# A change to a kernel

A Trainium2 kernel in raw Bass. Each change is traced through the code before it is run; then its result is given, and at the end why.

## The inputs

From the reference program:

~~~python
D_MODEL = 1024
BATCH = 1
SEQ = 256
DEPTH = 2
CHUNK = 64
N_EVEN = (DEPTH + 1) // 2
N_ODD = DEPTH // 2
EPS = 1e-6
NEG_INF = -1e30
HEAD_DIM = 64
A_HEADS = 8
A_KV_HEADS = 2
A_GROUP = A_HEADS // A_KV_HEADS
A_WINDOW = 128
A_WIN_CHUNKS = A_WINDOW // CHUNK
B_HEADS = 8
B_LEFT_CHUNKS = 8
B_MAX_REL = 256
A_Q_W = A_HEADS * HEAD_DIM
A_KV_W = A_KV_HEADS * HEAD_DIM
B_W = B_HEADS * HEAD_DIM
IN_W = A_Q_W + 2 * A_KV_W + 3 * B_W
IN_SPLITS = [A_Q_W, A_Q_W + A_KV_W, A_Q_W + 2 * A_KV_W, A_Q_W + 2 * A_KV_W + B_W, A_Q_W + 2 * A_KV_W + 2 * B_W]
MIX_W = A_Q_W + B_W
C_HEADS = 16
C_Q_LORA = 384
C_KV_LORA = 256
C_NOPE = 64
C_ROPE = 32
C_QK = C_NOPE + C_ROPE
C_V = 64
ROPE_THETA = 10000.0
Q_BLOCK = 128
D_FF = 2816
N_EXPERTS = 8
TOP_K = 2
EXPERT_FF = 3584
kernel_name = "hybrid_chunk_causal_swa_u2_mla_moe"
~~~

The reference program's inputs, by name, type and shape:

~~~text
x: float32 [1, 256, 1024]
ev_attn_norm: float32 [1, 1024]
ev_w_in: float32 [1, 1024, 2304]
ev_a_q_norm: float32 [1, 64]
ev_a_k_norm: float32 [1, 64]
ev_a_sinks: float32 [1, 8]
ev_b_q_norm: float32 [1, 64]
ev_b_k_norm: float32 [1, 64]
ev_b_rel_bias: float32 [1, 8, 513]
ev_w_out: float32 [1, 1024, 1024]
ev_ffn_norm: float32 [1, 1024]
ev_w_gate: float32 [1, 1024, 2816]
ev_w_up: float32 [1, 1024, 2816]
ev_w_down: float32 [1, 2816, 1024]
od_attn_norm: float32 [1, 1024]
od_w_dq: float32 [1, 1024, 384]
od_q_a_norm: float32 [1, 384]
od_w_uq: float32 [1, 384, 1536]
od_w_dkv: float32 [1, 1024, 288]
od_kv_a_norm: float32 [1, 256]
od_w_ukv: float32 [1, 256, 2048]
od_q_norm: float32 [1, 96]
od_k_norm: float32 [1, 96]
od_w_o: float32 [1, 1024, 1024]
od_ffn_norm: float32 [1, 1024]
od_router: float32 [1, 1024, 8]
od_e_gate: float32 [1, 8, 1024, 3584]
od_e_up: float32 [1, 8, 1024, 3584]
od_e_down: float32 [1, 8, 3584, 1024]
~~~

## The kernel

This version passes the check below. Parts that the changes do not touch are left out, as marked.

~~~python
from contextlib import ExitStack
import numpy as np
import concourse.bass as bass
from concourse import mybir
ALU = mybir.AluOpType
ACT = mybir.ActivationFunctionType
AX = mybir.AxisListType
F32 = mybir.dt.float32
F32R = mybir.dt.float32r
I32 = mybir.dt.int32
U32 = mybir.dt.uint32
P = 128
D = 1024
KD = D // P
SEQ = 256
TB = SEQ // P
# ... lines 17 to 20 left out
HD = 64
# ... lines 22 to 28 left out
N_EXP = 8
E_FF = 3584
CAP = 128
CAP_N = 64
# ... lines 33 to 36 left out
NW = 512
# ... lines 38 to 49 left out
E_PIECE = RING * PIECE // E_RING
E_KIND = 8
# ... lines 52 to 59 left out
ROW_BANKS = (1, 3)
# ... lines 61 to 86 left out
C_ID, C_TRI, C_IOTA, C_DIST, C_MASK, C_ROT = 0, 128, 256, 384, 768, 1152
# ... lines 88 to 95 left out
G_ALL = G_CK + 1
# ... lines 97 to 113 left out
    for b, at, keys in ((0, 0, P), (1, P, 2 * P)):
# ... lines 115 to 131 left out
    def add(stage, src, nk, n, place, kind="", c=0):
# ... lines 133 to 148 left out
        for kind, name in (("gate", "w_gate"), ("up", "w_up")):
# ... lines 150 to 158 left out
    for j, (stage, src, nk, n) in enumerate(small):
# ... lines 160 to 163 left out
        at = [first + i for i, (c, _) in enumerate(O_ORDER) if c == j]
# ... lines 165 to 193 left out
    return sum(len(ended_banks(kind, m)) for m in range(n + 1))
# ... lines 195 to 198 left out
def trunk(nc, a, out):
# ... lines 200 to 212 left out
    with ExitStack() as ctx:
        def sb(name, shape, dt=F32):
            return ctx.enter_context(nc.sbuf_tensor(name, shape, dt))
        def sem(name):
            return ctx.enter_context(nc.semaphore(name))
        ring = sb("ring", [P, RING, PIECE])
        beside = sb("beside", [P, E_PIECE])
# ... lines 220 to 226 left out
        hT_hi = sb("hT_hi", [P, KD, SEQ], F32R)
        hT_lo = sb("hT_lo", [P, KD, SEQ], F32R)
        aT_hi = sb("aT_hi", [P, 5, SEQ], F32R)
        aT_lo = sb("aT_lo", [P, 5, SEQ], F32R)
        gs = flat[:, TB * D:TB * D + TB * NW].rearrange("p (t n) -> p t n", t=TB)
        act_t = sb("act_t", [P, TB, NW])
        y = flat[:, TB * D + TB * NW:]
        cst = sb("cst", [P, C_ALL])
        ones = sb("ones", [P, P])
        g_cols = sb("g_cols", [P, G_ALL])
# ... lines 237 to 250 left out
        ident = cst[:, C_ID:C_ID + P]
# ... lines 252 to 258 left out
        gsf = flat[:, TB * D:TB * D + TB * NW]
# ... lines 260 to 288 left out
        bank = [ctx.enter_context(nc.psum_tensor(f"bank{i}", [P, NW], F32)) for i in range(8)]
# ... lines 290 to 312 left out
        h_ready = sem("h_ready")
        first_gained = sem("first_gained")
# ... lines 315 to 387 left out
        def o_place(dst, g):
            m = g % HEADS0
            r = 64 * (m % 2)
            return dst[r:r + 64, m // 2, :]
# ... lines 392 to 406 left out
        def in_copy(i, t):
            n = lin[i]["n"]
            dst, src = dest["in"](t, i, n), bank[4 + 2 * (i % 2) + t][:, 0:n]
            if i == 0:
                dst = dst.rearrange("p (g two d) -> p two g d", two=2, d=HD)
                src = src.rearrange("p (two g d) -> p two g d", two=2, d=HD)
            return dst, src
# ... lines 414 to 425 left out
        def turns_after(p, q):
            if q != p["q0"] + 1:
                return None
            return 0 if p["kind"] == "gate" and p["c"] == 1 else \
                LAST_CHUNK if p["kind"] == "down" and p["c"] == LAST_CHUNK - 1 else None
# ... lines 431 to 447 left out
        idx_next, idx_cur, zero_u = (idx_t[:, i:i + 1] for i in range(3))
# ... lines 449 to 451 left out
        gate_cur, rinv_cur, seen_rows, seen_y = (gates[:, i:i + 1] for i in range(2, 6))
        oh = act_t
        e_hi_at = [w_hi[:, p, :].rearrange("p (a n) -> p a n", a=8) for p in range(SPLITS)]
        e_hi_at += [hT_hi[:, :, CAP:2 * CAP]]
        e_lo_at = [w_lo[:, p, :].rearrange("p (a n) -> p a n", a=8) for p in range(SPLITS)]
# ... lines 457 to 464 stand in the diff
        n_rowsT = flat[:, E_FF:E_FF + NW].rearrange("p (a n) -> p a n", a=4)
        ring_flat = ring[:, :, :].rearrange("p a b -> p (a b)")
        besides = [beside[:, :]] + [w_plain[:, m, 0:E_PIECE] for m in range(2)]
# ... lines 468 to 475 stand in the diff
        xT_halves = [part.rearrange("p (k s) -> p k s", k=KD // 2) for part in (gsf, y)]
        logits_done = sem("logits_done")
        router_ready = sem("router_ready")
# ... lines 479 to 486 left out
        cur_ready = sem("cur_ready")
# ... lines 488 to 498 left out
        n_silu = sem("n_silu")
        n_block = sem("n_block")
        n_hidden = sem("n_hidden")
# ... lines 502 to 514 stand in the diff
        FACTOR = {"in": (NORM, rinv_ready, 1), "dq": (NORM, rinv_ready, 3), "dkv": (NORM, rinv_ready, 3),
                  "uq": (2, lat_rinv, 1), "ukv": (64, lat_rinv, 2)}
        HEAD_SUMS0 = 5
        SPLIT_FIRST = {1: "ffn", 2: "dq"}
# ... lines 519 to 536 left out
        def per_step(s, even, more, unit=1):
            return upto(s, 2 * unit, unit * (more + (1 if even else 2)))
        def after_next(s):
            return s[0], s[1] + 1
        def narrow_arrived(s, even, i):
# ... lines 542 to 554 left out
        def _(sp):
            def load_rows(which):
                if which == "bias":
                    for dst, keys in ((bias0, P), (bias1, 2 * P)):
                        src = bass.AP(a["ev_b_rel_bias"].tensor, MAX_REL + 1 - P,
                                      [[1, P], [2 * MAX_REL + 1, B_HEADS], [1, keys]])
                        sp.dma_start(dst, src).then_inc(braw_loaded, 16)
# ... lines 562 to 573 left out
            for n, p in enumerate(pieces):
# ... lines 575 to 593 left out
                dst = ring[:, p["place"], 0:p["nk"] * p["n"]].rearrange("p (k n) -> p k n", k=p["nk"])
                sp.dma_start(dst, p["src"]).then_inc(arrived[p["place"]], 16)
            def load(e, i, dst, signal, cols=slice(0, E_PIECE)):
                kind, j = ("gate", "up", "down")[i // E_KIND], i % E_KIND
                if kind == "down":
                    src = a["od_e_down"][0, bass.ds(e, 1), :, :].rearrange("o (h p r) n -> p (o h) (r n)", h=2, p=P)
                    src = src[:, j // 4, j % 4 * E_PIECE + cols.start:j % 4 * E_PIECE + cols.stop]
                else:
                    src = a["od_e_" + kind][0, bass.ds(e, 1), j * P:(j + 1) * P, :].rearrange("o p n -> p (o n)")
                sp.dma_start(dst[:, cols], src).then_inc(signal, 16)
# ... lines 604 to 637 left out
            def load_tail(e):
                i, ends = E_PIECES - 1, (0, E_PIECE - 2 * D, E_PIECE - D, E_PIECE)
                for m, signal in enumerate((e_arrived[i % E_RING], *tail_arrived)):
                    load(e, i, e_ring(i), signal, slice(ends[m], ends[m + 1]))
            def load_narrow(s, final=False):
                at = slice(LAST_SLOT, LAST_SLOT + 1) if final else bass.ds(upto(s, 2, 1), 1)
# ... lines 644 to 653 left out
            def load_wide(s):
                e = sp.value_load(ids[0:1, bass.ds(upto(s, 2, 2), 1)], min_val=0, max_val=N_EXP - 1)
# ... lines 656 to 682 left out
        def experts_pe(pe, three, turn_norm):
# ... lines 684 to 687 left out
            def turn_late(t):
                pe.wait_ge(hT_hi_ready, 3 * KD + 2)
                pe.wait_ge(x_added, X_ADDS[3] - TB + t + 1)
                for k in range(KD // 2, KD):
                    at = (k - KD // 2) % (4 if t == 0 else 2) * P
                    b = 2 if t == 0 else (3, 0)[(k - KD // 2) // 2]
                    mm = pe.transpose(bank[b][:, at:at + P], xres[:, t, k * P:(k + 1) * P], ident)
                mm.then_inc(hT_turned, 1)
            def logits(t, ks):
                for k in ks:
                    at = (KD + k) * N_EXP
                    half, kk = divmod(k, KD // 2)
                    mm = pe.matmul(bank[4][:, t * P:(t + 1) * P], xT(half, kk, slice(t * P, (t + 1) * P)),
                                   cst[:, C_DIST + at:C_DIST + at + P], start=(k == 0), stop=(k == KD - 1))
                return mm
            first_half, last_half = range(KD // 2), range(KD // 2, KD)
# ... lines 704 to 707 left out
            pe.wait_ge(hT_hi_ready, 3 * KD + 3)
            logits(0, last_half)
            logits(1, first_half)
            pe.wait_ge(hT_hi_ready, 3 * KD + 4)
            pe.wait_ge(hT_lo_ready, 3 * KD + 1)
# ... lines 713 to 723 left out
            def first_rows():
                pe.wait_ge(first_gained, 1)
                pe.wait_ge(h_ready, 1)
                pe.wait_ge(first_hot, 1)
                for k in range(KD):
                    for t in range(TB):
                        mm = pe.matmul(bank[N_FIRST_BANKS[k // 4]][:, (k % 4) * CAP_N:(k % 4 + 1) * CAP_N],
                                       h[:, t, k * P:(k + 1) * P], oh[:, t, 0:CAP_N], start=(t == 0), stop=(t == 1))
                    if k % 4 == 3:
                        mm.then_inc(rows_turned, 1)
            def place(b=7):
# ... lines 735 to 748 stand in the diff
                return bank[b][:, :].rearrange("p (a n) -> p a n", a=4)
            def quarter(s, n):
                pe.wait_ge(lo_ready, upto(s, EQ, NQ + n + 1))
                for m, u in enumerate(units_at(n)):
                    wh, wl = (at[place_of(n)][:, 4 * m:4 * m + 4, :] for at in (e_hi_at, e_lo_at))
                    kind, k, b = unit_of(u)
                    if kind == "down":
                        half = slice(k % 8 * P, (k % 8 + 1) * P)
                        mm = three(out(D_BANK[b]), eT_hi[:, half], eT_lo[:, half], wh, wl, k == 0, k == 2 * HALF_K - 1)
                    else:
                        mm = three(out((G_BANK if kind == "gate" else U_BANK)[b]), hT_hi[:, k, 0:CAP], hT_lo[:, k, 0:CAP],
                                   wh, wl, k == 0, b in ended_banks(kind, n))
                mm.then_inc(quarter_used, 1)
            def wide(s):
                def turn(g):
                    pe.wait_ge(e_hidden, upto(s, E_UNITS, 4 if g < 3 else E_UNITS))
                    for b in range(4):
                        half, r = divmod(4 * g + b, HALF_K)
                        at = half * HALF_K * P
                        mm = pe.transpose(bank[T_BANK[g % 2]][:, b * P:(b + 1) * P],
                                          ye_act[:, at + r:at + HALF_K * P:HALF_K], ident)
# ... lines 770 to 772 left out
                for n in range(EQ):
                    if n in (0, 2):
                        pe.wait_ge(e_lo, upto(s, 2, n // 2 + 1))
                    if n == 3:
                        pe.wait_ge(gate_taken, per_step(s, False, 1))
                    if n == up0:
                        pe.wait_ge(idx_ready, per_step(s, False, 2))
# ... lines 780 to 786 left out
                    quarter(s, n)
                    if n >= down0 and (n - down0) % 4 == 1 and n + 4 < EQ:
                        turn((n - down0) // 4 + 1)
                    if n == 21:
# ... lines 791 to 798 stand in the diff
                def turn(g):
                    pe.wait_ge(n_hidden, upto(nth, 4, 2 if g == 0 else 4))
                    first, tiles = N_TURNS[g]
                    for b in range(tiles):
                        half, r = divmod(first + b, HALF_K // 2)
                        at = half * HALF_K * P // 2
                        mm = pe.transpose(bank[N_T_BANK[g % 2]][:, b * P:(b + 1) * P],
                                          n_act[:, at + r:at + HALF_K * P // 2:HALF_K // 2], ident)
                    mm.then_inc(n_turned, 1)
                def both(dst, n, left, rights, first, final):
                    for g in range(2):
                        mm = pe.matmul(dst[g * CAP_N:(g + 1) * CAP_N, 0:n], left, rights[g], start=first, stop=final)
                    return mm
                def here(i):
                    if is_beside(s, i):
                        pe.wait_ge(beside_arrived[i - E_RING], 16)
                    else:
                        pe.wait_ge(e_arrived[i % E_RING], narrow_arrived(s, even, i))
# ... lines 817 to 820 left out
                for i in range(2 * E_KIND):
# ... lines 822 to 825 left out
                    if i == E_KIND and opening(s):
                        pe.wait_ge(idx_ready, 1)
                    elif i == E_KIND:
                        pe.wait_ge(y_ready, per_step(s, even, 0))
                        pe.wait_ge(idx_ready, per_step(s, even, 1 if after == "nothing" else 2))
                    held = besides[i - E_RING] if is_beside(s, i) else e_ring(i)
                    w = held.rearrange("p (m g) -> p g m", g=2)
                    left = n_rowsT[:, k % 4, k // 4 * CAP_N:(k // 4 + 1) * CAP_N]
                    for b, (at, n) in enumerate(N_BLOCKS):
                        mm = both(bank[4 * up + b], n, left, [w[:, g, at:at + n] for g in range(2)], k == 0, k == KD - 1)
                        if k == KD - 1 and b < 3:
# ... lines 837 to 845 left out
                    if i == 5 and after == "wide":
                        pe.wait_ge(slot_ready, per_step(s, True, 2))
# ... lines 848 to 850 left out
                for k in range(2 * HALF_K):
# ... lines 852 to 854 left out
                    if after == "nothing" and k >= 2 * HALF_K - 2:
# ... lines 856 to 858 left out
                    left = n_actT[:, k // 2 * P + k % 2 * CAP_N:k // 2 * P + (k % 2 + 1) * CAP_N]
                    at = k * D
                    mm = both(bank[N_D_BANK], NW, left, [ring_flat[:, at + g * NW:at + (g + 1) * NW] for g in range(2)],
                              k == 0, k == 2 * HALF_K - 1)
                    if any((E_UNITS * (j + 1) - 1) // 2 == k for j in range(E_KIND)):
                        mm.then_inc(n_used, 1)
# ... lines 865 to 875 stand in the diff
                narrow((None, pair))
                wide((None, pair))
            pe.wait_ge(route_ready, 1)
            over = pe.value_load(ids[0:1, OVER_AT:OVER_AT + 1], min_val=0, max_val=OVER)
            with pe.Fori(0, over + (WIDES - 1 - PLAIN)) as u:
                narrow((u, PLAIN))
                wide((u, PLAIN))
            narrow((over + (WIDES - 1), 0))
            wide((over + (WIDES - 1), 0))
            narrow((over + WIDES, 0), "nothing")
        @block.tensor
        def _(pe):
            normed = {stage_pieces(s)[0]: n for n, s in enumerate(("in", "ffn", "dq"))}
            def three(dst, hi, lo, whi, wlo, first, final):
                pe.matmul(dst, hi, whi, start=first, stop=False)
                pe.matmul(dst, lo, whi, start=False, stop=False)
                return pe.matmul(dst, hi, wlo, start=False, stop=final)
            def product(q, dst, s_hi, s_lo, ks=None):
# ... lines 894 to 896 left out
                if n in normed:
                    pe.wait_ge(hT_lo_ready, KD * normed[n] + k0 + kn)
                for k in ks or range(k0, k0 + kn):
                    for o in range(0, p["n"], NW):
                        for t in range(TB):
                            m = min(NW, p["n"] - o)
                            at = (k - k0) * p["n"] + o
                            mm = three(dst(t, o // NW)[:, 0:m], s_hi(k, t), s_lo(k, t),
# ... lines 905 to 911 left out
            def flags(p, k):
                if p["kind"] == "rows":
                    return k == 0 and p["c"] == 0, k == p["nk"] - 1 and p["c"] == 1
                if p["kind"] != "down":
                    return k == 0, k == p["nk"] - 1
                lastc = max(x["c"] for x in pieces if x["kind"] == "down")
# ... lines 918 to 922 left out
            def turn_norm(n, banks=range(4)):
                for b in banks:
# ... lines 925 to 928 left out
                    for kk in range(2):
                        for t in range(TB):
                            k = 2 * b + kk
                            at = kk * SEQ + t * P
                            mm = pe.transpose(norm_bank(n, b)[:, at:at + P], xres[:, t, k * P:(k + 1) * P], ident)
                    mm.then_inc(hT_turned, 1)
            def turn_latents(ks, src, of):
                pe.wait_ge(copied_act, of["na"])
                pe.wait_ge(copied_dve, of["nd"])
                for k in ks:
                    for t in range(TB):
                        mm = pe.transpose(lat_at(k)[:, t * P:(t + 1) * P],
                                          src[:, t, (k - ks[0]) * P:(k - ks[0] + 1) * P], ident)
# ... lines 942 to 950 left out
            def o_last_quarter():
# ... lines 952 to 957 left out
                for t in range(TB):
                    for k in (k0, k0 + 1):
                        at = (k - k0) * NW
                        rows = slice(t * P, (t + 1) * P)
                        mm = three(o_bank(j, t)[:, :], hT_hi[:, k, rows], hT_lo[:, k, rows],
# ... lines 963 to 996 left out
            def heads0():
                def turn(u, dst):
                    for t in range(TB):
                        mm = pe.transpose(dst[:, t * P:(t + 1) * P], q_pair(u, t), ident)
                    if turns_k(u):
                        for t in range(TB):
                            mm = pe.transpose(dst[:, SEQ + t * P:SEQ + (t + 1) * P], k_pair(u, t), ident)
# ... lines 1004 to 1009 left out
                for i in range(STEPS0):
# ... lines 1011 to 1038 left out
                    if 0 <= n < HEADS0:
# ... lines 1040 to 1043 left out
                        for m in range(3):
                            mm = pe.transpose(bank[0][:, m * P:(m + 1) * P], pn[:, n % 2, m * P:(m + 1) * P], ident)
# ... lines 1046 to 1059 left out
            def attention(g0, g1):
                for i in range(g0, g1 + 5):
                    if i < g1:
# ... lines 1063 to 1065 left out
                        for j, src in enumerate((qs(0), qs(1), ks(0), ks(1))):
                            mm = pe.transpose(bank[i % 2][0:w, j * P:(j + 1) * P], src, ident)
# ... lines 1068 to 1085 left out
                    if g0 <= j < g1:
# ... lines 1087 to 1089 left out
                        for m in range(3):
                            mm = pe.transpose(bank[6][:, m * P:(m + 1) * P],
                                              pn[:, j % 2, m * P:(m + 1) * P], ident)
# ... lines 1093 to 1107 left out
            def ffn():
                chunks = max(pieces[n]["c"] for n in stage_pieces("ffn")) + 1
                width = [min(NW, D_FF - c * NW) for c in range(chunks)]
                def turn(c):
                    pe.wait_ge(hidden_ready, c + 1)
                    for b in range(width[c] // P):
                        for t in range(TB):
                            at = (b % 2) * SEQ + t * P
                            mm = pe.transpose(bank[2 * (c % 2) + b // 2][:, at:at + P],
                                              act_t[:, t, b * P:(b + 1) * P], ident)
                    mm.then_inc(hidden_turned, 1)
                for n in stage_pieces("ffn"):
                    p = pieces[n]
                    c = p["c"]
                    if p["kind"] == "gate" and c >= 2:
                        pe.wait_ge(hidden_ready, c)
                    if p["kind"] == "up" and c >= 1:
                        pe.wait_ge(aT_lo_ready, c)
                    if p["kind"] == "down":
# ... lines 1127 to 1129 left out
                    base = {"gate": gate_bank(c), "up": 2 - 2 * (c % 2), "down": 4}[p["kind"]]
                    for q in range(p["q0"], p["q1"]):
                        if p["kind"] == "down":
# ... lines 1133 to 1138 left out
                    if p["kind"] == "down" and c < chunks - 2:
# ... lines 1140 to 1147 left out
            pe.transpose(bank[7][:, 0:G_ALL], g_rows, ident[0:G_ALL, 0:G_ALL]).then_inc(gains_turned, 1)
# ... lines 1149 to 1175 left out
        def experts_act(act, link):
# ... lines 1177 to 1189 left out
            act.wait_ge(first_gained, 1)
            link(half_squares(0, 0))
            act.activation(ss[:, 2:2 + TB], ss[:, 0:TB], ACT.Identity, bias=eps[:, 0:1], scale=1.0 / D)
            act.wait_ge(hT_turned, 4 * 3 + 3)
            act.activation(xT(1, slice(0, KD // 2), slice(0, P)), bank[2][:, :].rearrange("p (a n) -> p a n", a=4),
# ... lines 1195 to 1198 left out
            link(half_squares(1, NORM))
            for t in range(TB):
                o = act.activation(rt[:, NORM + t:NORM + t + 1], ss[:, NORM + t:NORM + t + 1], ACT.Sqrt,
# ... lines 1202 to 1210 stand in the diff
                o = act.activation(route[:, 13, t:t + 1], route[:, 12, t:t + 1], ACT.Exp,
                                   scale=rinv[:, NORM + t:NORM + t + 1])
            o.then_inc(e_once, 1)
            def take_gathered(first, banks):
                for m in range(2):
                    act.wait_ge(rows_turned, first + m)
                    act.activation(hT_hi[:, 4 * m:4 * m + 4, 0:CAP],
                                   bank[banks[m]][:, :].rearrange("p (a n) -> p a n", a=4), ACT.Copy)\
                       .then_inc(e_hi, 1)
            act.activation(rt[:, 1:2], eps[:, 0:1], ACT.Silu)
            for m in range(2):
                act.wait_ge(rows_turned, m + 1)
                act.activation(n_rowsT[:, :, m * CAP_N:(m + 1) * CAP_N],
                               bank[N_FIRST_BANKS[m]][:, 0:4 * CAP_N].rearrange("p (a n) -> p a n", a=4), ACT.Copy)\
                   .then_inc(first_rows_half if m == 0 else n_rows, 1)
            act.wait_ge(idx_ready, 1)
            act.activation(cur_pair, next_pair, ACT.Copy).then_inc(gate_taken, 1)
            def take_half_rows(turned, src):
                act.wait_ge(rows_turned, turned)
# ... lines 1230 to 1236 left out
            def next_pair_taken(s, narrow):
                act.wait_ge(y_ready, per_step(s, narrow, 1))
                act.wait_ge(idx_ready, per_step(s, narrow, 2))
                act.activation(cur_pair, next_pair, ACT.Copy).then_inc(gate_taken, 1)
            def wide(s):
# ... lines 1242 to 1246 left out
                for n in range(EQ):
# ... lines 1248 to 1260 left out
                    if n == 73:
                        take_half_rows(per_step(s, False, 2, 2), bank[0])
                act.wait_ge(quarter_used, upto(s, EQ, NQ + EQ))
                act.wait_ge(gate_taken, per_step(s, False, 1))
                act.wait_ge(idx_taken, per_step(s, False, 1))
                for half in range(2):
                    o = act.activation(ye[:, half * NW:(half + 1) * NW], bank[D_BANK[half]][:, :], ACT.Copy,
# ... lines 1268 to 1270 left out
            def narrow(s, after="wide"):
                even = not opening(s)
                nth = after_next(s)
                act.wait_ge(gate_taken, per_step(s, even, 1))
# ... lines 1275 to 1286 left out
                if after == "wide":
                    take_gathered(per_step(s, True, 2, 2) - 1, ROW_BANKS)
                    for n in range(2):
                        split(s, n)
                elif after == "narrow":
                    take_half_rows(per_step(s, even, 2, 2), bank[ROW_BANKS[0]])
                act.wait_ge(n_used, upto(nth, E_PIECES, E_PIECES))
                act.wait_ge(gate_taken, per_step(s, even, 1))
                act.wait_ge(idx_taken, per_step(s, even, 1))
                act.activation(ye[:, 0:NW], bank[N_D_BANK][:, :], ACT.Copy, scale=gate_cur).then_inc(y_ready, 1)
                if after != "nothing":
                    next_pair_taken(s, even)
                if after == "wide":
                    for n in range(2, AHEAD):
                        split(s, n)
            narrow(FIRST, "narrow")
            for pair in range(PLAIN):
                narrow((None, pair))
                wide((None, pair))
            act.wait_ge(route_ready, 1)
            over = act.value_load(ids[0:1, OVER_AT:OVER_AT + 1], min_val=0, max_val=OVER)
            with act.Fori(0, over + (WIDES - 1 - PLAIN)) as u:
                narrow((u, PLAIN))
                wide((u, PLAIN))
            narrow((over + (WIDES - 1), 0))
            wide((over + (WIDES - 1), 0))
            narrow((over + WIDES, 0), "nothing")
        @block.scalar
        def _(act):
# ... lines 1316 to 1321 left out
            def split_to(q1):
                while split[0] < min(q1, NQ):
# ... lines 1324 to 1328 left out
                    elif n == 1 and q - p["q0"] < 3:
                        act.wait_ge(second_arrived[q - p["q0"]], 16)
                    elif n == 1:
                        act.wait_ge(arrived[p["place"]], 16)
                    elif k0 == 0:
# ... lines 1334 to 1341 left out
            def square_sums(n):
# ... lines 1343 to 1351 left out
                act.activation(rt[:, NORM:NORM + TB], ss[:, NORM:NORM + TB], ACT.Sqrt, bias=eps[:, 0:1],
                               scale=1.0 / D).then_inc(norm_sqrt, 1)
            def norm(n):
# ... lines 1355 to 1359 left out
                for k in range(KD):
# ... lines 1361 to 1368 left out
                    act.activation(hT_hi[:, k, :], bank[k // 2][:, (k % 2) * SEQ:(k % 2 + 1) * SEQ], ACT.Copy,
                                   scale=g_cols[:, G_FWD[n] + k:G_FWD[n] + k + 1]).then_inc(hT_hi_ready, 1)
# ... lines 1371 to 1390 left out
            def in_evict(i):
                act.wait_ge(quarter_used, pieces[i]["q1"])
                act.wait_ge(rinv_ready, 1)
                dst, src = in_copy(i, 0)
                act.activation(dst, src, ACT.Copy, scale=rinv[:, NORM:NORM + 1]).then_inc(copied_act, 1)
# ... lines 1396 to 1414 left out
            def heads0():
                act.wait_ge(rows_loaded, 48)
                for i in range(STEPS0):
                    for u in (0, 1) if i == 0 else ():
                        act.wait_ge(qk_turned, 2 * u + 2)
                        src = bank[2 * u]
                        o = act.activation(qT0[:, u, :], src[:, 0:SEQ], ACT.Copy, scale=g_cols[:, G_AQ:G_AQ + 1])
                        if turns_k(u):
                            o = act.activation(kT_of(u), src[:, SEQ:2 * SEQ], ACT.Copy,
                                               scale=g_cols[:, G_AK:G_AK + 1])
# ... lines 1425 to 1442 left out
                    if i in TURN_STEP:
# ... lines 1444 to 1448 left out
                        else:
                            act.activation(qT0[:, u % 2, :], bank[0][:, 0:SEQ], ACT.Copy,
                                           scale=g_cols[:, G_BQ:G_BQ + 1])
                            act.activation(kT_of(u), bank[0][:, SEQ:2 * SEQ], ACT.Copy,
                                           scale=g_cols[:, G_BK:G_BK + 1]).then_inc(qkT_ready, 2)
# ... lines 1454 to 1636 left out
        def rope(eng, v, turned, table, link):
            half = C_ROPE // 2
            n = v.shape[1]
# ... lines 1640 to 1649 left out
        def experts_dve(dve, projection, split_to, link):
            R = lambda i: route[:, i, :].rearrange("p (t e) -> p t e", e=N_EXP)
            def between(j):
                if j == 0:
# ... lines 1654 to 1656 left out
                    dve.tensor_tensor(by_k(router_gained), by_k(router),
                                      g_cols[:, G_FWD[3]:G_FWD[3] + KD].unsqueeze(2).to_broadcast([P, KD, N_EXP]),
# ... lines 1659 to 1662 left out
                    o.then_inc(first_gained, 1)
# ... lines 1664 to 1667 left out
            dve.tensor_reduce(lower, ident[:, CAP_N:], AX.X, ALU.add)
            below = cst[:, C_IOTA:C_IOTA + N_EXP].unsqueeze(1).to_broadcast([P, TB, N_EXP])
            link(dve.tensor_scalar(R(14), below, -float(N_EXP), None, ALU.add))
            wide = lambda v: v.unsqueeze(2).to_broadcast([P, TB, N_EXP])
            raw = bank[4][:, 0:TB * P].rearrange("p (t c) -> p t c", t=TB)[:, :, 0:N_EXP]
            dve.wait_ge(logits_done, 1)
            for n, (src, hot, top) in enumerate(((raw, 2, 10), (R(3), 4, 11))):
# ... lines 1675 to 1682 left out
                link(dve.tensor_tensor(R(hot), R(14), wide(first), ALU.is_equal))
# ... lines 1684 to 1692 left out
            iota = cst[:, C_IOTA:C_IOTA + CAP]
            dve.wait_ge(first_gained, 1)
            dve.wait_ge(h_ready, 1)
            dve.wait_ge(norm_sqrt, 4)
            for t in range(TB):
                o = dve.tensor_scalar(oh[:, t, 0:CAP].rearrange("p (b n) -> p b n", b=2),
                                      iota[:, 0:CAP_N].unsqueeze(1).to_broadcast([P, 2, CAP_N]),
# ... lines 1700 to 1711 left out
            def take_placed(b=7):
                dve.tensor_scalar(idx_next, bank[b][:, 0:1], NOBODY, None, ALU.add)
                dve.tensor_copy(next_pair, bank[b][:, 1:3]).then_inc(idx_ready, 1)
            def take_halves_placed(b=7):
                dve.tensor_scalar(idx_next, bank[b][:, 0:1], 2.0, lower, ALU.mult, ALU.add)
                dve.tensor_copy(next_pair, bank[b][:, 1:3]).then_inc(idx_ready, 1)
            def take_gathered(first, banks):
                for m in range(2):
                    dve.wait_ge(e_hi, first + m)
                    dve.tensor_tensor(hT_lo[:, 4 * m:4 * m + 4, 0:CAP],
                                      bank[banks[m]][:, :].rearrange("p (a n) -> p a n", a=4),
                                      hT_hi[:, 4 * m:4 * m + 4, 0:CAP].bitcast(F32), ALU.subtract).then_inc(e_lo, 1)
# ... lines 1724 to 1729 left out
            link(dve.tensor_scalar(narrow_by, rank, WIDES - 0.5, float(CAP - CAP_N), ALU.is_gt, ALU.mult))
            link(dve.tensor_tensor(cnt[:, 7, :], cnt[:, 0, :], narrow_by, ALU.add))
            link(dve.tensor_scalar(cnt[:, 1, :], cnt[:, 7, :], float(CAP) + 0.5, None, ALU.is_gt))
# ... lines 1733 to 1739 left out
            def next_cur(s, narrow, last=False):
                at = bass.ds(LAST_SLOT if last else upto(s, 2, 2 if narrow else 3), 1)
                dve.tensor_copy(pick_t[:, :, 1:2], gate_t[:, :, at])
                dve.tensor_copy(cur[:, :].unsqueeze(2), pos_t[:, :, at]).then_inc(cur_ready, 1)
                dve.wait_ge(cur_ready, per_step(s, narrow, 1))
            def placed_again(s, narrow):
                dve.wait_ge(placed, per_step(s, narrow, 2))
                dve.wait_ge(gate_taken, per_step(s, narrow, 1))
                dve.wait_ge(idx_taken, per_step(s, narrow, 1))
            def half_slot():
                for t in range(TB):
                    o = dve.tensor_scalar(oh[:, t, 0:CAP].rearrange("p (b n) -> p b n", b=2),
                                          iota[:, 0:CAP_N].unsqueeze(1).to_broadcast([P, 2, CAP_N]),
                                          cur[:, t:t + 1], None, ALU.is_equal)
                o.then_inc(slot_ready, 1)
            def full_slot():
                for t in range(TB):
                    o = dve.tensor_scalar(oh[:, t, 0:CAP], iota, cur[:, t:t + 1], None, ALU.is_equal)
                o.then_inc(slot_ready, 1)
            def wide(s, final=False):
# ... lines 1760 to 1788 left out
            def narrow(s, after="wide"):
                even = not opening(s)
                nth = after_next(s)
                if opening(s):
                    dve.wait_ge(sorted_ready, 1)
                elif s[0] is not None:
                    dve.wait_ge(spare_ready, 1)
                if after == "wide":
                    next_cur(s, True)
                    full_slot()
                    placed_again(s, True)
                    take_placed()
                elif after == "narrow":
                    next_cur(s, False)
                    half_slot()
                    placed_again(s, False)
# ... lines 1805 to 1813 left out
                if after == "wide":
                    take_gathered(upto(s, 2, 1), ROW_BANKS)
# ... lines 1816 to 1819 left out
            narrow(FIRST, "narrow")
            for pair in range(PLAIN):
                narrow((None, pair))
                wide((None, pair))
            dve.wait_ge(route_ready, 1)
            over = dve.value_load(ids[0:1, OVER_AT:OVER_AT + 1], min_val=0, max_val=OVER)
            with dve.Fori(0, over + (WIDES - 1 - PLAIN)) as u:
                narrow((u, PLAIN))
                wide((u, PLAIN))
            narrow((over + (WIDES - 1), 0))
            wide((over + (WIDES - 1), 0), final=True)
            narrow((over + WIDES, 0), "nothing")
        @block.vector
        def _(dve):
# ... lines 1834 to 1854 left out
            def norm(n):
                if n == 0:
                    dve.wait_ge(gains_turned, 1)
                    link(dve.tensor_copy(g_cols[:, :], bank[7][:, 0:G_ALL]))
                    dve.tensor_scalar(g_cols[:, G_AQ:G_AQ + 1], g_cols[:, G_AQ:G_AQ + 1], HD ** -0.5, None, ALU.mult)
                    dve.tensor_scalar(g_cols[:, G_BQ:G_BQ + 1], g_cols[:, G_BQ:G_BQ + 1], HD ** -0.5, None, ALU.mult)\
                       .then_inc(gain_cols_ready, 1)
                    dve.wait_ge(gain_cols_ready, 1)
                for k in range(KD):
# ... lines 1864 to 1867 left out
                    dve.wait_ge(hT_hi_ready, KD * n + 2 * (k // 2) + 2)
                    dve.scalar_tensor_tensor(hT_lo[:, k, :], bank[k // 2][:, (k % 2) * SEQ:(k % 2 + 1) * SEQ],
                                             g_cols[:, G_FWD[n] + k:G_FWD[n] + k + 1], hT_hi[:, k, :].bitcast(F32),
# ... lines 1871 to 1901 left out
            def in_evict(i):
                dve.wait_ge(quarter_used, pieces[i]["q1"])
                dst, src = in_copy(i, 1)
                dve.tensor_scalar(dst, src, rinv[:, NORM + 1:NORM + 2], None, ALU.mult).then_inc(copied_dve, 1)
# ... lines 1906 to 2066 left out
            def ffn():
                for n in stage_pieces("ffn"):
# ... lines 2069 to 2074 left out
                    if p["kind"] == "up":
# ... lines 2076 to 2082 left out
                    if p["kind"] == "down" and c < ffn_chunks - 2:
# ... lines 2084 to 2113 left out
            def lat_low(ks):
                for k in ks:
                    dve.wait_ge(lat_hi, (2, 2, 3, 5, 5)[k])
                    col = G_QA + k
                    dve.scalar_tensor_tensor(aT_lo[:, k, :], lat_at(k), g_cols[:, col:col + 1],
# ... lines 2119 to 2201 left out
        def _(pool):
# ... lines 2203 to 2235 left out
            def row_sum(dst, src, tmp):
                link(pool.tensor_tensor(tmp[:, :, 0:4], src[:, :, 0:4], src[:, :, 4:8], ALU.add))
                link(pool.tensor_tensor(tmp[:, :, 4:6], tmp[:, :, 0:2], tmp[:, :, 2:4], ALU.add))
                return pool.tensor_tensor(dst.unsqueeze(2), tmp[:, :, 4:5], tmp[:, :, 5:6], ALU.add)
# ... lines 2240 to 2262 left out
            pool.dma_start(acf[:, 0:D], a["od_ffn_norm"].to_broadcast([P, D])).then_inc(gain_row_loaded, 16)
            pool.dma_start(router.rearrange("p (k e) -> p k e", e=N_EXP),
                           a["od_router"][0].rearrange("(k p) e -> p k e", p=P)).then_inc(gain_row_loaded, 16)
            pool.wait_ge(gain_row_loaded, 32)
            for t in range(TB):
# ... lines 2268 to 2276 stand in the diff
            w1, w2 = route[:, 15, 0:TB], route[:, 15, TB:2 * TB]
            pool.memset(gate_t[:, :, N_EXP:], 0.0)
            pool.memset(pos_t[:, :, N_EXP:], -1.0)
# ... lines 2280 to 2282 left out
            pool.tensor_tensor(R(6), R(2), wide(w1), ALU.mult)
            link(pool.tensor_tensor(R(9), R(4), wide(w2), ALU.mult))
# ... lines 2285 to 2293 left out
            def by_slot(dst, src, nt):
# ... lines 2295 to 2301 left out
                return pool.tensor_tensor(dst.unsqueeze(3), v[:, :, :, 0:1], v[:, :, :, 1:2], ALU.add)
            link(by_slot(pos_t[:, :, 0:N_EXP], [R(8)[:, t, :] for t in range(TB)], TB))
            by_slot(gate_t[:, :, 0:N_EXP], [R(6)[:, t, :] for t in range(TB)], TB).then_inc(sorted_ready, 1)
            pool.wait_ge(sorted_ready, 1)
            pool.wait_ge(idx_ready, 1)
            pool.tensor_copy(idx_cur, idx_next).then_inc(idx_taken, 1)
            link(by_slot(ids_f[:, 0:N_EXP].unsqueeze(1), [iota_e], 1))
# ... lines 2309 to 2315 stand in the diff
                link(pool.memset(cnt[:, 2, :], 0.0))
                for e in range(1, N_EXP):
                    link(pool.tensor_tensor(cnt[:, 2, e:e + 1], cnt[:, 2, e - 1:e], cnt[:, 1, e - 1:e], ALU.add))
                at = 2 * WIDES + 1
# ... lines 2320 to 2322 left out
                for o in range(OVER):
# ... lines 2324 to 2331 left out
                    pool.tensor_scalar(pos_t[:, :, slot], pos_t[:, :, slot], -float(CAP), None, ALU.add)
                    link(pool.tensor_tensor(R(9), R(6), pick, ALU.mult))
                    link(row_sum(gate_t[:, :, slot], R(9), R(3)))
                    pool.tensor_copy(gate_t[:, :, slot + 1], gate_t[:, :, slot])
                    link(pool.tensor_tensor(cnt[:, 3, :], cnt[:, 3, :], cst[:, C_IOTA:C_IOTA + N_EXP], ALU.mult))
# ... lines 2337 to 2347 stand in the diff
                pool.indirect_dma_start(to, bass.IndirectOffsetOnAxis(ap=idx_cur, axis=0), results, None,
# ... lines 2349 to 2369 stand in the diff
                else:
                    exchanged(s, even)
            narrow(FIRST, "narrow")
            for pair in range(PLAIN):
                narrow((None, pair))
                wide((None, pair))
            with pool.Fori(0, over + (WIDES - 1 - PLAIN)) as u:
                narrow((u, PLAIN))
                wide((u, PLAIN))
            narrow((over + (WIDES - 1), 0))
            wide((over + (WIDES - 1), 0))
            narrow((over + WIDES, 0), "nothing")
# ... lines 2382 to 2385 left out
def kernel(**inputs):
# ... lines 2387 to 2393 left out
    for name, v in given.items():
        arrays[f"in_{name}_dram"] = v
        args[name] = nc.dram_tensor(f"in_{name}_dram", v.shape, mybir.dt.from_np(v.dtype), kind="ExternalInput").ap()
    out = nc.dram_tensor("out_0_dram", (1, SEQ, D), F32, kind="ExternalOutput").ap()
# ... lines 2398 to 2400 left out
~~~

## The check

Each version is built for the chip and then run in the instruction-level simulator with its race detector on. The run must end, and the outputs must be finite and agree with the reference within bounds. A version can fail by a data race, a semaphore race, a deadlock, NaN or inf, wrong values, a read of memory that it has not written, or a refusal by the build. The simulator fills memory that was never written with NaN and refuses most reads of bytes that still belong to an earlier tile. The race detector takes semaphore waits and drains, with what follows from them, as order. Queue order serves between TensorE's matmuls and transposes, except in the row-tile case below; on another engine it does not order a compute instruction's write after an earlier compute instruction's read, whatever the distance. It also counts as data races, when nothing orders them, two engines on one PSUM bank and 32-partition quadrant, reads included; two matmuls from different row tiles of one tiling mode into one bank and quadrant; and two Pool instructions in which different Q7 cores both read or both write the same 16 partitions, the cores being counted from each operand's start partition. A wait on an engine's compute instruction covers its earlier compute instructions. Most reads of SBUF or PSUM bytes last written under another tensor's name are refused, padding included.

## Change 1, to the kernel above

~~~diff
--- before.py
+++ after.py
@@ -457,8 +457,7 @@
         e_lo_at += [hT_lo[:, :, CAP:2 * CAP]]
         eT_hi = aT_hi[:, :, :].rearrange("p a n -> p (a n)")
         eT_lo = aT_lo[:, :, :].rearrange("p a n -> p (a n)")
-        he = h[:, 0, :]
-        ye = h[:, 1, :]
+        ye = beside[:, 0:D]
         ye_act = flat[:, 0:E_FF]
         n_act = flat[:, 0:E_FF // 2]
         n_actT = flat[:, E_FF // 2:E_FF]
@@ -468,8 +467,6 @@
         key, rank, narrow_by = (cnt[:, i, :] for i in (4, 5, 6))
         higher = kr[:, :, :].rearrange("p t n -> p (t n)").rearrange("p (e f) -> p e f", e=N_EXP)
         spread = ones[:, :].rearrange("p (t j e) -> p t j e", t=TB, j=N_EXP)
-        h_rows = nc.dram_tensor("h_rows", (SEQ, D), F32, kind="Internal").ap()
-        h_halves = h_rows.rearrange("s (b d) -> (s b) d", b=2)
         out_halves = out[0].rearrange("s (b d) -> (s b) d", b=2)
         router = cst[:, C_DIST:C_DIST + KD * N_EXP]
         router_gained = cst[:, C_DIST + KD * N_EXP:C_DIST + 2 * KD * N_EXP]
@@ -502,13 +499,11 @@
         n_turned = sem("n_turned")
         n_actT_ready = sem("n_actT_ready")
         sorted_ready = sem("sorted_ready")
-        h_stored = sem("h_stored")
         x_stored = sem("x_stored")
         placed = sem("placed")
         idx_ready = sem("idx_ready")
         idx_taken = sem("idx_taken")
         gate_taken = sem("gate_taken")
-        gathered = sem("gathered")
         rows_turned = sem("rows_turned")
         y_ready = sem("y_ready")
         scattered = sem("scattered")
@@ -735,14 +730,18 @@
                 for t in range(TB):
                     mm = pe.matmul(bank[b][:, 0:3], oh[:, t, 0:CAP], pick_t[:, t, :], start=(t == 0), stop=(t == 1))
                 mm.then_inc(placed, 1)
-            def turn_half_rows(dst):
-                for b in range(4):
-                    mm = pe.transpose(dst[:, b * P:(b + 1) * P], he[:, b * P:(b + 1) * P], ident)
+            def slot_half_rows(dst):
+                for k in range(KD):
+                    at = k % 4 * P + k // 4 * CAP_N
+                    for t in range(TB):
+                        mm = pe.matmul(dst[:, at:at + CAP_N], h[:, t, k * P:(k + 1) * P], oh[:, t, 0:CAP_N],
+                                       start=(t == 0), stop=(t == 1))
                 mm.then_inc(rows_turned, 2)
-            def turn_rows(banks):
+            def slot_rows(banks):
                 for k in range(KD):
-                    mm = pe.transpose(bank[banks[k // 4]][:, (k % 4) * P:(k % 4 + 1) * P],
-                                      he[:, k * P:(k + 1) * P], ident)
+                    for t in range(TB):
+                        mm = pe.matmul(bank[banks[k // 4]][:, (k % 4) * P:(k % 4 + 1) * P],
+                                       h[:, t, k * P:(k + 1) * P], oh[:, t, 0:CAP], start=(t == 0), stop=(t == 1))
                     if k % 4 == 3:
                         mm.then_inc(rows_turned, 1)
             def out(b):
@@ -791,8 +790,7 @@
                         pe.wait_ge(slot_ready, per_step(s, False, 2))
                         place()
                     if n == 72:
-                        pe.wait_ge(gathered, per_step(s, False, 1, 16))
-                        turn_half_rows(bank[0])
+                        slot_half_rows(bank[0])
             def narrow(s, after="wide"):
                 even = not opening(s)
                 nth = after_next(s)
@@ -865,11 +863,10 @@
                     if k % 8 == 2 and k + 8 < 2 * HALF_K + 4:
                         turn(k // 8 + 1)
                     if k == 20 and after != "nothing":
-                        pe.wait_ge(gathered, per_step(s, even, 1, 16))
                         if after == "wide":
-                            turn_rows(ROW_BANKS)
+                            slot_rows(ROW_BANKS)
                         else:
-                            turn_half_rows(bank[ROW_BANKS[0]])
+                            slot_half_rows(bank[ROW_BANKS[0]])
             first_rows()
             narrow(FIRST, "narrow")
             for pair in range(PLAIN):
@@ -1202,9 +1199,6 @@
                                    bias=ss[:, 2 + t:3 + t], scale=1.0 / D)
             o.then_inc(norm_sqrt, 1)
             act.activation(rt[:, 0:1], eps[:, 0:1], ACT.Exp)
-            act.wait_ge(first_gained, 1)
-            act.wait_ge(h_ready, 1)
-            act.dma_start(h_rows.rearrange("(t p) d -> p t d", p=P), h[:, :, :]).then_inc(h_stored, 16)
             act.wait_ge(mask_ready, 1)
             act.wait_ge(rinv_ready, 4)
             for t in range(TB):
@@ -2268,9 +2262,6 @@
                 pool.wait_ge(x_added, X_ADDS[3] - TB + t + 1)
                 o = pool.tensor_tensor(h[:, t, NW:], xres[:, t, NW:], acf[:, NW:D], ALU.mult)
             o.then_inc(h_ready, 1)
-            def gather(dst, src):
-                pool.indirect_dma_start(dst, None, src, bass.IndirectOffsetOnAxis(ap=idx_next, axis=0),
-                                        bounds_check=src.shape[0] - 1, oob_is_err=False).then_inc(gathered, 16)
             link(pool.memset(zero_u, 0))
             R = lambda i: route[:, i, :].rearrange("p (t e) -> p t e", e=N_EXP)
             wide = lambda v: v.unsqueeze(2).to_broadcast([P, TB, N_EXP])
@@ -2309,7 +2300,6 @@
             pool.tensor_copy(ids[0:1, 0:N_EXP], ids_f[0:1, 0:N_EXP]).then_inc(ids_ready, 1)
             over = pool.value_load(ids[0:1, OVER_AT:OVER_AT + 1], min_val=0, max_val=OVER)
             pool.wait_ge(x_stored, 16)
-            pool.wait_ge(h_stored, 16)
             def spares():
                 link(pool.tensor_tensor(R(1), R(8), narrow_by.unsqueeze(1).to_broadcast([P, TB, N_EXP]), ALU.add))
                 link(pool.tensor_scalar(R(1), R(1), 1.0 - CAP, None, ALU.add))
@@ -2337,11 +2327,6 @@
                     link(row_sum(ids_f[:, slot:slot + 1], cnt[:, 3:4, :], cnt[:, 0:1, :]))
                     link(pool.tensor_copy(ids_f[:, slot + 1:slot + 2], ids_f[:, slot:slot + 1]))
                 pool.tensor_copy(ids[0:1, at:SLOTS], ids_f[0:1, at:SLOTS]).then_inc(spare_ready, 1)
-            def fetch(s, even, dst, rows):
-                pool.wait_ge(idx_ready, per_step(s, even, 2))
-                pool.wait_ge(rows_turned, per_step(s, even, 1, 2))
-                pool.tensor_tensor(seen_rows, g_cols[:, 0:1], g_cols[:, 0:1], ALU.add)
-                gather(dst, rows)
             def add(s, even, to, results):
                 pool.wait_ge(y_ready, per_step(s, even, 1))
                 pool.tensor_tensor(seen_y, g_cols[:, 0:1], g_cols[:, 0:1], ALU.add)
@@ -2349,21 +2334,16 @@
                                         bounds_check=to.shape[0] - 1, oob_is_err=False, compute_op=ALU.add)\
                     .then_inc(scattered, 16)
             def exchanged(s, even):
-                pool.wait_ge(gathered, per_step(s, even, 1, 16))
+                pool.wait_ge(idx_ready, per_step(s, even, 2))
                 pool.wait_ge(scattered, per_step(s, even, 1, 16))
                 pool.tensor_tensor(idx_cur, idx_next, zero_u, ALU.add).then_inc(idx_taken, 1)
             def wide(s):
-                fetch(s, False, he[:, 0:NW], h_halves)
                 if starts(s):
                     spares()
                 add(s, False, out[0], ye)
                 exchanged(s, False)
             def narrow(s, after="wide"):
                 even = not opening(s)
-                if after == "wide":
-                    fetch(s, even, he, h_rows)
-                elif after == "narrow":
-                    fetch(s, even, he[:, 0:NW], h_halves)
                 add(s, even, out_halves, ye[:, 0:NW])
                 if after == "nothing":
                     pool.wait_ge(scattered, per_step(s, even, 1, 16))
~~~

### Trace

1. The diff in order:
   - `ye` moves from `h[:, 1, :]` to `beside[:, 0:D]`, and `he` goes.
   - `h_rows`, `h_halves`, `h_stored` and `gathered` go.
   - `turn_half_rows` becomes `slot_half_rows`, and `turn_rows` becomes `slot_rows`. Both are PE matmuls of `h` by `oh`, into `bank[0]` or banks 1 and 3, raising `rows_turned`.
   - The PE waits on `gathered` at n == 72 and k == 20 go.
   - The ACT store of `h` goes, with its waits on `first_gained` and `h_ready`.
   - The Pool `gather`, `fetch` and `h_stored` wait go. `exchanged` now waits `idx_ready` instead of `gathered`.

2. Does `beside` still hold weights when ACT writes `ye`? It is `besides[0]`, read by PE in `held = besides[i - E_RING] if is_beside(s, i)`, in the gate/up loop. ACT first does `act.wait_ge(n_used, upto(nth, E_PIECES, E_PIECES))`, which is met by increments on later down matmuls. PE had waited `beside_arrived` at 16 before its read, so the DMA into the buffer is ordered too. The name and the F32 dtype are unchanged, and D = 1024 columns fit if `E_PIECE` is at least 1024. `load_tail` cuts at `E_PIECE - 2 * D`, so it is at least 2048. This closes.

3. Can ACT overwrite `ye` while the scatter still reads it? `add` increments `scattered`, `exchanged` waits for it and then increments `idx_taken`, and ACT waits `idx_taken` before each `ye` write. In the other direction the scatter waits `y_ready`. The first step's ACT wait on `idx_taken` is met by the opening `idx_cur` copy, and there is no earlier scatter. The move is ordered by those lines.

4. Is the half-row layout right? Formerly partition 64*half + n held D-half `half` of token n, and transpose b put it at column b*128 + 64*half + n. Now k = 0 gives at = 0, k = 3 gives 384, k = 4 gives 0 + 64 = 64, and k = 7 gives 384 + 64 = 448. D tile k = 4*half + b lands at b*128 + 64*half, which is the same place. `half_slot` puts the same 64 one-hot columns in both halves of `oh`, so `0:CAP_N` is one full set. The full form writes k%4*128 in two banks, as the transposes did. The values agree.

5. Are the accumulation flags right? Each column group runs t = 0 with start and t = 1 with stop before the next k. The Trainium skill's PSUM page says that `first_mm` clears the bits over the bank and quadrants but not the data. A finished neighbouring group therefore keeps its sums, and no two groups are open together. All matmuls take K = 128 and M = 128 from partition 0, so no different row tiles meet.

6. Is `h` intact and written? Pool writes `h` and increments `h_ready`. PE waits `first_gained` and `h_ready` in `first_rows`. The two printed later users that overwrote it, `he` and `ye`, are gone. Unselected slots give 0 times a finite number.

7. Does the loss of `gathered` leave Pool's `idx_cur` copy loose? `idx_next` is written by DVE just before `idx_ready`, and `exchanged` waits `idx_ready` to the same `per_step(s, even, 2)` that `fetch` used. DVE rewrites `idx_next` only after `idx_taken` in `placed_again`. This closes.

8. `oh` now has a second, later reader. DVE writes it in `half_slot` or `full_slot`, and PE waits `slot_ready` before `place()`. The row matmuls follow on PE, so their read comes after the write. What holds DVE's next write of `oh` behind them? Before the change `place()` was the last reader, and DVE's `placed_again` waited `placed`. Now the last reader raises `rows_turned`, and no DVE line was added for that.

9. Case narrow followed by wide. DVE ends that narrow with `take_gathered(upto(s, 2, 1), ROW_BANKS)`, which waits `e_hi`. ACT increments `e_hi` after waiting `rows_turned` in its own `take_gathered`. The reader is finished before the wide's `oh` write, so this closes.

10. Case `narrow(FIRST, "narrow")` followed by `narrow((None, 0))`.
    - In FIRST, DVE writes a half-slot `oh`, then `placed_again(s, False)`, then goes on to its hidden-activation lines (1805 to 1813, left out).
    - The `take_gathered` branch is under `after == "wide"` and does not run.
    - PE's last `turn` is issued for k%8 == 2 with k + 8 < 32, where `HALF_K` is 14: k = 2, 10 and 18. So all turns come before k == 20.
    - At k == 20 PE runs `slot_half_rows(bank[ROW_BANKS[0]])`, sixteen matmuls reading `oh[:, t, 0:CAP_N]`.
    - Anything DVE awaits through `n_turned` is therefore at most the k == 18 transposes, which precede these reads.

11. Then DVE enters `narrow((None, 0))`. It is not opening and `s[0]` is None, so neither `sorted_ready` nor `spare_ready` is awaited. `next_cur(s, True)` waits only DVE's own `cur_ready`, and `full_slot()` writes `oh[:, t, 0:CAP]` at once. `gate_taken` and `idx_taken`, which would trail the rows, are awaited only afterwards in `placed_again`. For this boundary ACT's `take_half_rows` waits `rows_turned`, but its result goes to `n_rows` and PE. No printed DVE line takes it in before the write. SBUF bytes of `act_t` are thus read by PE and written by DVE with nothing printed between them.

12. Could the timing save it? PE must finish k = 18 to 20, then do sixteen fp32 matmuls. DVE needs only its last activation copy and two small copies. The overlap is likely in time as well, and the detector accepts only semaphore order.

13. Case wide followed by narrow. PE reads `oh` at n == 72, and DVE's next narrow again begins with `next_cur` and `full_slot`. The DVE split waits in lines 1760 to 1788 are left out and may cover n == 72 through `quarter_used`. This one stays undecided and is not needed.

14. Ranking: layout, flags, `ye` and the index exchange all hold. The exposed place is the write of `oh` in the second narrow against the first narrow's row matmuls. It arises at the first step boundary and would be reported as a data race before any output is compared. The only doubt is a DVE wait in the left-out tail of `narrow`. The forecast is a data race on `oh`.

Verdict before the run: it fails with a data race (chance of passing: 22 in 100).

### Result

The version failed with a data race.

~~~text
RaceCondition: Single-core race (core 0)
READ(act_t) without proper synchronization with prior op WRITE(act_t) which is DVE instruction #602, but this READ is only synchronized with DVE instructions through #599.
Prior Instruction I-10615 : DVE TensorScalarPtr wait:S[cur_ready]>=2 out=[dt.float32@act_t_set:[[1024, 128], [1, 128]]] in=[dt.float32@cst_set+256:[[1290, 128], [1, 128]], dt.float32@cur_set:[[2, 128], [1, 1]]] op0=AluOpType.is_equal reverse0=False op1=AluOpType.bypass reverse1=False apply_transpose=False is_tensor_scalar_addr=False is_scalar_tensor_tensor=False is_tensor_tensor_scan=False negate_second_output=False 
Current Instruction I-3920 :  PE Matmult out=[dt.float32@bank1_set:[[512, 128], [1, 64]]] in=[dt.float32@act_t_set:[[1024, 128], [1, 64]], dt.float32@h_set:[[2048, 128], [1, 128]]] start_tensor_calc=True stop_tensor_calc=False tile_size=(128, 128) tile_position=(0, 0) 
~~~

## Trying a fix

Steps 10 and 11 found it: I-10615 (DVE #602, `cur_ready`>=2) is the `full_slot` write, and I-3920 is the 64-column `slot_half_rows` read into `bank1`; PE is synchronized only through #599. DVE must await the preceding `rows_turned` count; `next_cur` serves every printed slot write.

~~~diff
--- before.py
+++ after.py
@@ -1737,4 +1737,5 @@
                 dve.tensor_copy(cur[:, :].unsqueeze(2), pos_t[:, :, at]).then_inc(cur_ready, 1)
                 dve.wait_ge(cur_ready, per_step(s, narrow, 1))
+                dve.wait_ge(rows_turned, per_step(s, narrow, 1, 2))
             def placed_again(s, narrow):
                 dve.wait_ge(placed, per_step(s, narrow, 2))
~~~

The counts fit: `first_rows` gives 2, which the FIRST step awaits; its `slot_half_rows` makes 4, which the next narrow awaits before `full_slot`. The PE reads need no later DVE slot, so no deadlock is expected. The left-out wide body likely calls `next_cur` too. The remaining risk is a second race hidden behind this one, perhaps on `beside` or a PSUM bank that the removed `gathered` waits had ordered. Chance of passing: 77 in 100.

The patched version passed the check.

The run confirms that the wait removes the race and brings no deadlock; the patched version was not run on a chip. It cures the fault, giving up DVE's early `oh` overwrite beside PE's row matmuls. "`next_cur` serves every printed slot write" is too wide: the opening `oh[:, t, 0:CAP]` write has none before it. That the wide body calls `next_cur` was guessed; the wait was not tested there alone. The counts rest on `upto` and `FIRST`, whose definitions are left out.

## Why change 1 failed

The deciding rule is from the Trainium skill's architecture overview: engines run in parallel and synchronize only through semaphores. Before the change `place()` was the last reader of `oh`, and `dve.wait_ge(placed, ...)` in `placed_again` covered it; the row transposes read `he`. A chip would be harmed, since PE can select rows with the next slot's one-hots.

The trace in hindsight. The forecast was right, and by the real cause. Steps 8, 10 and 11 decided it, and they hold.

Step 10 rested on left-out DVE lines for what that narrow awaits. Step 11 did so for where `take_half_rows` leads, and step 12 guessed the timing. Step 12 is also wrong that the detector accepts only semaphore order: it takes drains too, and queue order between TensorE instructions, though neither serves here. Step 6 is too wide in saying that Pool writes `h`: the printed Pool line writes only `h[:, t, NW:]`, and `first_gained` is raised by DVE. The result settles the doubt kept in step 14: no hidden DVE wait covers this pair, and the write did come ahead of the read.

Step 13, wide followed by narrow, stays open for the failing version, which was not run past the error. In the patched version the wait in `next_cur` stands before `full_slot()` there too.

To carry over. When a change gives a shared operand a later reader on another engine, check that the next overwrite waits, directly or through another engine, for a semaphore raised after that new reader, at every boundary between step kinds; a wait tied to the former last reader no longer covers it.
